# A change to a kernel

A Trainium2 kernel in raw Bass. Each change is traced through the code before it is run; then its result is given, and at the end why.

## The inputs

From the reference program:

~~~python
D_MODEL = 1024
BATCH = 1
SEQ = 256
DEPTH = 1
HEAD_DIM = 128
H_DELTA = D_MODEL // HEAD_DIM
DK_DELTA = HEAD_DIM
DV_DELTA = HEAD_DIM
CONV_WIDTH = 4
CHUNK = 64
H_DIFF = D_MODEL // HEAD_DIM
DH_DIFF = HEAD_DIM // 2
DV_DIFF = HEAD_DIM
Q_BLOCK = 128
N_BUCKETS = 32
MAX_DISTANCE = 128
N_EXPERTS = 32
TOP_K = 4
D_FF = D_MODEL
SWIGLU_LIMIT = 7.0
SWIGLU_ALPHA = 1.702
EXPERT_BLOCK = 256
EPS = 1e-6
W_DELTA_QK = H_DELTA * DK_DELTA
W_DELTA_V = H_DELTA * DV_DELTA
W_DIFF_QK = H_DIFF * 2 * DH_DIFF
W_DIFF_V = H_DIFF * DV_DIFF
CONV_CH = 2 * W_DELTA_QK + W_DELTA_V
IN_SPLITS = (W_DELTA_QK, W_DELTA_QK, W_DELTA_V, W_DELTA_V, H_DELTA, H_DELTA,
             W_DIFF_QK, W_DIFF_QK, W_DIFF_V, D_MODEL, D_MODEL)
D_IN = sum(IN_SPLITS)
kernel_name = 'hybrid_gdn_diffattn_moe_block'
_drawn_inputs = setup_inputs
def setup_inputs(seed: int = 0) -> dict:
    key = jax.random.key(seed)
    ks = jax.random.split(key, 24)
    def nrm(k, shape, scale):
        return scale * jax.random.normal(k, shape, jnp.float32)
    dt = jnp.exp(jax.random.uniform(ks[5], (DEPTH, H_DELTA), jnp.float32, math.log(1e-3), math.log(1e-1)))
    return {
        'x': nrm(ks[0], (BATCH, SEQ, D_MODEL), 1.0),
        'g_mix': 1.0 + nrm(ks[1], (DEPTH, D_MODEL), 0.02),
        'w_in': nrm(ks[2], (DEPTH, D_MODEL, D_IN), D_MODEL ** -0.5),
        'b_gate': nrm(ks[3], (DEPTH, 2, D_MODEL), 0.1),
        'conv_w': nrm(ks[4], (DEPTH, CONV_WIDTH, CONV_CH), CONV_WIDTH ** -0.5),
        'a_log': jnp.log(jax.random.uniform(ks[6], (DEPTH, H_DELTA), jnp.float32, 1.0, 16.0)),
        'dt_bias': dt + jnp.log(-jnp.expm1(-dt)),
        'g_delta_out': 1.0 + nrm(ks[7], (DEPTH, DV_DELTA), 0.02),
        'q_norm': 1.0 + nrm(ks[8], (DEPTH, DH_DIFF), 0.02),
        'k_norm': 1.0 + nrm(ks[9], (DEPTH, DH_DIFF), 0.02),
        'lambda_q1': nrm(ks[10], (DEPTH, DH_DIFF), 0.1),
        'lambda_k1': nrm(ks[11], (DEPTH, DH_DIFF), 0.1),
        'lambda_q2': nrm(ks[12], (DEPTH, DH_DIFF), 0.1),
        'lambda_k2': nrm(ks[13], (DEPTH, DH_DIFF), 0.1),
        'g_subln': 1.0 + nrm(ks[14], (DEPTH, DV_DIFF), 0.02),
        'rel_bias': nrm(ks[15], (N_BUCKETS, H_DIFF), 0.5),
        'w_o': nrm(ks[16], (DEPTH, D_MODEL, D_MODEL), D_MODEL ** -0.5),
        'g_ffn': 1.0 + nrm(ks[17], (DEPTH, D_MODEL), 0.02),
        'w_router': nrm(ks[18], (DEPTH, D_MODEL, N_EXPERTS), D_MODEL ** -0.5),
        'b_router': nrm(ks[19], (DEPTH, N_EXPERTS), 0.01),
        'w_up': nrm(ks[20], (DEPTH, N_EXPERTS, D_MODEL, 2 * D_FF), D_MODEL ** -0.5),
        'b_up': nrm(ks[21], (DEPTH, N_EXPERTS, 2 * D_FF), 0.02),
        'w_down': nrm(ks[22], (DEPTH, N_EXPERTS, D_FF, D_MODEL), D_FF ** -0.5),
        'b_down': nrm(ks[23], (DEPTH, N_EXPERTS, D_MODEL), 0.02),
    }
def setup_inputs(seed=0):
    import zlib
    import numpy as np
    out = dict(_drawn_inputs(seed))
    spreads = {}
    factors = {'lambda_q1': 5.385, 'b_up': 5.65, 'b_down': 6.483, 'g_delta_out': 3.145}
    for name, (base, spread) in spreads.items():
        noise = np.random.default_rng([zlib.crc32(name.encode()), seed]).standard_normal(out[name].shape)
        drawn = base * np.exp(spread * noise) if base else spread * noise
        out[name] = __import__('jax').numpy.asarray(drawn.astype(out[name].dtype))
    for name, factor in factors.items():
        out[name] = (out[name] * factor).astype(out[name].dtype)
    return out
~~~

## The kernel

This version passes the check below. Parts that the changes do not touch are left out, as marked.

~~~python
import math
from contextlib import ExitStack
import concourse.bass as bass
import numpy as np
from concourse import mybir
F32 = mybir.dt.float32
BF16 = mybir.dt.bfloat16
I32 = mybir.dt.int32
U32 = mybir.dt.uint32
ALU = mybir.AluOpType
ACT = mybir.ActivationFunctionType
AX_X = mybir.AxisListType.X
# ... lines 13 to 28 left out
def block_kernel(nc, x, g_mix, w_in, b_gate, conv_w, a_log, dt_bias, g_delta_out, q_norm, k_norm,
                 lambda_q1, lambda_k1, lambda_q2, lambda_k2, g_subln, rel_bias, w_o, g_ffn,
                 w_router, b_router, w_up, b_up, w_down, b_down, out):
    _, T, D = x.shape
    NB = T // P
    KC = D // P
    H = D // P
# ... lines 36 to 86 left out
    after = {}
# ... lines 88 to 90 left out
    put(1, ("vt", 0))
    put(2, ("nr", 1), ("vt", 1))
# ... lines 93 to 101 left out
    put(17, ("yt", 0), ("ktd", 0))
# ... lines 103 to 107 left out
    put(23, ("yt", 1))
    put(24, ("o0",))
    put(25, ("qs",))
# ... lines 111 to 129 left out
        after[i].sort(key=lambda it: {"aw": 0, "a2": 0, "grow": 1, "a1": 3}.get(it[0], 2))
# ... lines 131 to 148 left out
    USES_A = {"kq", "kt", "vt", "n2", "y1", "y2", "y3", "yt", "s1", "o0", "ks", "qs", "o1"}
    nA = {it: i for i, it in enumerate([it for it in sched if it[0] in USES_A])}
# ... lines 151 to 153 left out
    with ctx:
# ... lines 155 to 157 left out
        def sem(name):
            return ctx.enter_context(nc.semaphore(name))
# ... lines 160 to 188 left out
        Vp = heads_of(ring[:, 1, 0:2 * D])
# ... lines 190 to 193 left out
        kend = ring[:, 7, 2 * D:3 * D].rearrange("p (h j) -> p h j", h=H)
        S1 = ring[:, 7, 3 * D:].rearrange("p (h j) -> p h j", h=H)
        Y2 = [S1, kend]
# ... lines 197 to 238 left out
        OA_h = heads_of(buf_b[:, :])
# ... lines 240 to 245 left out
        psA = pb[:, 2:4, :].rearrange("p b (h j) -> p (b h) j", h=4)
# ... lines 247 to 251 left out
        m_dram = nc.dram_tensor("m_blocks", [64, 1024], F32)
        t_dram = nc.dram_tensor("t_blocks", [64, 1024], F32)
        at = [0]
        def small(n=16):
            at[0] += n
            return sm[:, at[0] - n:at[0]]
        def small_bh():
            return small(16).rearrange("p (b h) -> p b h", b=2)
        ba_a, beta, t1, t2, gg, gc, egc, bhat, kinv, qeps, so, rsd, odss, oss = (small_bh() for _ in range(14))
        kx, kw, ow, ox = (small_bh() for _ in range(4))
        kdec, negc, dtb, alog = (small(8) for _ in range(4))
        qs_, ks_, rq, rk, tq, tk = (small(32) for _ in range(6))
        ss, rr, rt2, lamc, lamv = small(2), small(2), small(2), small(2), small(4)
        mx, nmx, es, ers = (small(8).rearrange("p (i c) -> p i c", i=2) for _ in range(4))
        maxc, nrnd = small(1), small(1)
        gffn_pairs = small(8)
        ssx = small(4).rearrange("p (i b) -> p i b", i=2)
        ssp = small(4).rearrange("p (b n) -> p b n", b=2)
        conv_c = par[:, 0:96].rearrange("p (w t) -> p w t", w=4)
        gmix_c, gffn_c, qkn_c = par[:, 96:104], par[:, 104:112], small(1)
        kn_c = small(1)
        moe, moe2 = buf_a, buf_b
        xg = moe[:, 0:512].rearrange("p (c s) -> p c s", c=8)
        glu, lin = moe[:, 512:1024], moe[:, 1024:1536]
        sgm = moe[:, 1536:2048]
        act = lin
        xgt = sgm
        actT = moe2[:, 0:512].rearrange("p (j h s) -> p j h s", j=4, h=2)
        ys = moe2[:, 0:512]
        GT = moe2[:, 512:768]
        selg = moe2[:, 768:1024].rearrange("p (b s) -> p b s", b=2)
        sel = plan[:, 0:128].rearrange("p (b s) -> p b s", b=2)
        posm = plan[:, 128:448].rearrange("p (b c) -> p b c", b=2)
        gate4 = plan[:, 448:768].rearrange("p (b c) -> p b c", b=2)
        oh4 = late[:, 0:256].rearrange("p (b j e) -> p b j e", b=2, j=4)
        lg = late[:, 256:320].rearrange("p (b e) -> p b e", b=2)
        gat = late[:, 320:384].rearrange("p (b e) -> p b e", b=2)
        top8 = late[:, 384:400].rearrange("p (b e) -> p b e", b=2)
        idx8 = late[:, 400:416].rearrange("p (b e) -> p b e", b=2)
        wtop = late[:, 432:440].rearrange("p (b e) -> p b e", b=2)
        s4, t4 = late[:, 440:442], late[:, 442:444]
        chob = late[:, 448:480].bitcast(BF16).rearrange("p (b e) -> p b e", b=2)
        x1T = hT
        idx_u = idx8.bitcast(U32)
        s_x = [sem(f"x_half_loaded_{i}") for i in range(2)]
        s_par, s_small, s_rbld, s_wba = sem("params_loaded"), sem("small_and_lambdas_loaded"), sem("rel_bias_loaded"), sem("wba_loaded")
        s_rows = sem("gain_rows_loaded")
        s_gmx = sem("g_mix_loaded")
        s_piece = [sem(f"w_loaded_{i}") for i in range(3)]
        s_q = {q: sem(f"w_quarter_loaded_{q}") for q in ("B11", "B22", "B21")}
        s_tb, s_t3b, s_t, s_t3 = sem("growing_sum_begun"), sem("third_sum_begun"), sem("first_sum_added"), sem("third_sum_added")
        s_pool, s_dve, s_act = sem("pool_chain"), sem("dve_chain"), sem("act_chain")
        s_const = sem("identity_then_constants_built")
        s_bupld, s_bup, s_bgst = sem("b_up_loaded"), sem("b_up_split"), sem("b_up_terms_placed")
        s_t5st, s_t5 = sem("t5_rows_stored"), sem("t5_bias_loaded")
        s_ss, s_tr, s_xT, s_hT = sem("row_squares"), sem("transposes_done"), sem("scaled_xT_blocks_ready"), sem("hT_halves_then_their_sums_ready")
        s_w0, s_w1 = [sem(f"first_tile_half_loaded_{i}") for i in range(2)], sem("second_tile_then_own_line_loaded")
        s_rr = sem("rr_ready_then_turned_then_copied")
        s_ptr, s_parc = sem("g_mix_then_params_transposed"), sem("params_ready")
        s_pj, s_pjf = sem("projections_done"), sem("projections_taken")
        s_cf, s_tadd = sem("group_results_ready"), sem("quarter_added_by_vector")
        s_conv, s_sig, s_silu = sem("conv_done"), sem("conv_tanh_done"), sem("silu_done")
# ... lines 314 to 320 stand in the diff
        s_t0 = [sem(f"inverse_loaded_{b}") for b in range(NB)]
        s_off, s_s0 = sem("t0_zeroed_then_inverse_begun_then_m_diagonal_cleared"), sem("s0_ready")
        s_var, s_root = sem("variance_ready"), sem("inverse_root_ready")
        s_bar = sem("beta_a_rows_summed_then_copied")
        s_nrow, s_nt = sem("norm_rows_copied"), sem("norm_rows_turned_then_taken")
        s_sqp, s_red = sem("qd_kd_squared"), sem("qd_kd_reduced")
        s_kds = sem("kd_scaled")
        s_lam = sem("lambda_ready")
        s_lg, s_nm, s_ex = sem("logits_done"), sem("row_max_ready"), sem("exp_done")
        s_aw, s_atr, s_aT = sem("attn_weights_ready"), sem("attn_transposed"), sem("attnT_ready")
        s_od, s_ode = sem("attn_output_done"), sem("attn_output_taken")
        s_oap, s_oar = sem("oa_squared"), sem("oa_reduced")
        s_gs, s_gm, s_gd = sem("gate_tanh_done"), sem("gate_product_done"), sem("oa_factor_then_scaled_then_gain_product_done")
        s_mix, s_mtr, s_mixT = sem("mix_ready"), sem("mix_transposed"), sem("mixT_ready")
        s_wo, s_x1 = sem("w_o_product_done"), sem("x1_ready")
        s_lr, s_top, s_tex, s_cho = sem("router_logits_done"), sem("top_values_ready"), sem("top_exp_done"), sem("choice_ready")
        s_cs, s_plan = sem("positions_summed"), sem("route_plan_ready")
        s_ml, s_bdn, s_wrt = sem("moe_params_loaded"), sem("b_down_loaded"), sem("router_scaled")
        s_xtr1, s_x1T, s_xTl, s_zero, s_gpad = sem("x1_transposed"), sem("x1T_ready"), sem("last_x1T_quarters_ready"), sem("moe_tiles_zeroed"), sem("padded_gates_ready")
        s_sst = sem("x1_half_squares")
        s_x1q, s_xtrq = sem("last_x1_quarters_ready"), sem("last_x1_quarters_transposed")
        s_slab = [sem(f"slab_loaded_{i}") for i in range(PERIOD)]
        s_sused = sem("slabs_used")
        s_upb = sem("last_up_second_columns_loaded")
        s_dna = sem("last_but_one_down_second_half_loaded")
        s_dnb = [sem(f"last_down_row_{j}_loaded") for j in (2, 3)]
        s_sel, s_sele, s_selg = sem("token_selection_ready"), sem("bias_selection_ready"), sem("gate_selection_ready")
        s_gath0 = sem("first_half_of_first_tokens_gathered")
        s_gath, s_xgt, s_xtr = sem("tokens_gathered"), sem("gathered_rows_taken"), sem("gathered_transposed")
        s_xg, s_up0, s_up, s_glu, s_lin = sem("token_halves_ready"), sem("up_first_half_done"), sem("up_done"), sem("glu_ready"), sem("lin_ready")
        s_sgm, s_actv, s_actr, s_actT = sem("swiglu_sigmoid_done"), sem("act_ready"), sem("act_transposed"), sem("actT_ready")
        s_dn, s_ys, s_gtr, s_GT, s_comb = sem("down_done"), sem("ys_ready"), sem("gates_then_their_selections_transposed"), sem("GT_ready"), sem("expert_combined")
        s_mdve = sem("moe_dve_chain")
        s_fin, s_res, s_resa, s_out = sem("all_experts_summed"), sem("result_ready"), sem("result_ready_act"), sem("result_stored")
        block = ctx.enter_context(nc.Block())
        win = w_in[0]
        def w_piece(n):
            c = GROUPS[n // 2] + 512 * (n % 2)
            return win[:, c:c + 512].rearrange("(k p) n -> p k n", p=P)
        def w_quarter(g, q):
            k, n = q if g == Z else (int(q in ("B21", "B22")), int(q in ("B11", "B21")))
            return win[4 * P * k:4 * P * k + 4 * P, GROUPS[3 + g] + 512 * n:GROUPS[3 + g] + 512 * n + 512].rearrange("(k p) n -> p k n", p=P)
        def quarter_at(g, q):
            return quarter(g, q).rearrange("p (k n) -> p k n", k=4)
        def w_o_at(n, k):
            i, half = W_O_PLACES[(n, k)]
            return ring[:, i, 2 * D * half:2 * D * half + 2 * D].rearrange("p (k n) -> p k n", k=4)
        def w_o_quarter(n, k):
            return w_o[0][4 * P * k:4 * P * k + 4 * P, 512 * n:512 * n + 512].rearrange("(k p) n -> p k n", p=P)
        Z_LOADED, W_O_LOADED = {0: (2, 64), 1: (0, 80)}, {0: (1, 80), 1: (2, 96)}
        def turn_of(g):
            return SEVEN.index(g) + 1
        def results(g, n):
            return 5 * (turn_of(g) - 1) + n
        def group_out(g, k):
            b, n_ = OUTS[k]
            if g >= GA:
                return gate_out[k]
            return (qdt, kdt, vd, gz)[g][:, b, 512 * n_:512 * n_ + 512]
        def piece_at(n):
            return ring[:, w_place(n), :].rearrange("p (k n) -> p k n", n=512)
        def piece_count(n):
# ... lines 383 to 387 left out
        def _(sp):
# ... lines 389 to 403 left out
            def load(s):
                m = s % PERIOD
                if s == PERIOD - 1:
                    sp.dma_start(slot(s)[:, 2 * D:4 * D], slab(s)[:, 2 * D:4 * D]).then_inc(s_dnb[0], 16)
                    sp.sem_inc(s_dnb[1], 16)
# ... lines 409 to 418 left out
                else:
                    sp.dma_start(slot(s), slab(s)).then_inc(s_slab[m], 16)
                    if m == LAST_UP % PERIOD:
                        sp.sem_inc(s_upb, 16)
                    elif m == NEXT_DOWN % PERIOD:
                        sp.sem_inc(s_dna, 16)
                    elif m == LAST_DOWN % PERIOD:
                        sp.sem_inc(s_dnb[0], 16)
                        sp.sem_inc(s_dnb[1], 16)
            def front_dead(i):
                if i <= 1:
                    sp.wait_ge(s_psAf, nA[("o1",)] + 1)
                elif i == 2:
                    sp.wait_ge(s_psAf, nA[("o1",)] + 1)
# ... lines 433 to 482 left out
            sp.wait_ge(s_psAf, nA[("kq", 1, 1)] + 1)
# ... lines 484 to 570 left out
            def refill(j, r, e):
# ... lines 572 to 584 left out
                if j == LAST_UP % PERIOD:
                    sp.sem_inc(s_upb, 16)
                elif j == NEXT_DOWN % PERIOD:
                    sp.sem_inc(s_dna, 16)
                elif j == LAST_DOWN % PERIOD:
                    sp.sem_inc(s_dnb[0], 16)
                    sp.sem_inc(s_dnb[1], 16)
# ... lines 592 to 616 left out
        def _(pool):
# ... lines 618 to 641 left out
            pool.sem_inc(s_const, 1)
# ... lines 643 to 661 left out
            pool.sem_inc(s_bup, 1)
# ... lines 663 to 665 left out
            pool.sem_inc(s_off, 1)
# ... lines 667 to 686 left out
                pool.dma_start(quarter_at(g, "T3"), w_quarter(g, "B22"), accum_op=ALU.add).then_inc(s_t3, 16)
            pool.wait_ge(s_mst, 16 * 8)
            for b in range(NB):
                for d in range(4):
                    ins = pool.memset(Mt[32 * d:32 * d + 32, b, :, 32 * d:32 * d + 32], 0.0)
            ins.then_inc(s_off, 1)
            pool.wait_ge(s_off, 3)
            first_sum(KD)
            third_sum(KD)
            first_sum(VD)
            third_sum(VD)
            first_sum(GA)
            pool.wait_ge(s_psA, nA[("y3", 1)] + 1)
            pool.dma_start(gbias, b_gate.to_broadcast([P, 2, D])).then_inc(s_ml, 16)
            third_sum(GA)
            first_sum(GB)
            third_sum(GB)
            pool.wait_ge(s_mtr, 4)
            link(pool.memset(ys, 0.0))
            pool.memset(selg, 0.0).then_inc(s_zero, 1)
            for n_ in range(2):
                pool.dma_start(ys[64 * n_:64 * n_ + E, :], b_down[0][:, 512 * n_:512 * n_ + 512]).then_inc(s_bdn, 16)
        @block.scalar
        def _(act_e):
            sc = nc.scalar
            n = [0]
            def link(ins):
                n[0] += 1
                ins.then_inc(s_act, 1)
                act_e.wait_ge(s_act, n[0])
            act_e.dma_start(rows2[0:8, :], g_mix[0:1].rearrange("a (t p) -> (a t) p", p=P)).then_inc(s_gmx, 16)
            act_e.dma_start(par_rows[0:96, :], conv_w[0].rearrange("w (t p) -> (w t) p", p=P)).then_inc(s_par, 16)
            act_e.dma_start(rows2[8:16, :], g_ffn[0:1].rearrange("a (t p) -> (a t) p", p=P)).then_inc(s_par, 16)
            for i, src in enumerate((q_norm, k_norm)):
                for m in range(2):
                    act_e.dma_start(rows2[16 + i:17 + i, 64 * m:64 * m + 64], src[0:1, :]).then_inc(s_par, 16)
            act_e.wait_ge(s_const, 1)
            sc.activation(maxc, ident[:, 0:1], ACT.Sqrt)
            for i in range(2):
                act_e.wait_ge(s_x[i], 16)
                for b in range(NB):
                    sc.activation(xsq[:, b, 512 * i:512 * i + 512], xt[:, b, 512 * i:512 * i + 512], ACT.Square, accum_out=ssx[:, i, b:b + 1]).then_inc(s_ss, 1)
            def root(name, y, w):
                act_e.wait_ge(s_var, ROOTS.index(name) + 1)
                sc.activation(y, w, ACT.Sqrt).then_inc(s_root, 1)
            root("x", rr, rt2)
            act_e.wait_ge(s_rr, 2)
            sc.copy(rr_rows, pb[:, 7, P:P + T]).then_inc(s_rr, 1)
            def tok2(ap):
                return ap.rearrange("p (b j) -> p b j", b=2)
            def silu_out(t):
                return vT[:, t - 16, :].rearrange("p (b j) -> p b j", b=2) if t >= 16 else kqT[:, t % 8, :, t // 8, :]
            def conv_tanh(t):
                act_e.wait_ge(s_conv, t + 1)
                if t >= 3:
                    act_e.wait_ge(s_silu, t - 2)
                sc.activation(sg[:, t % 3, :], acc[:, t % 3, :], ACT.Tanh).then_inc(s_sig, 1)
            def square(t):
                act_e.wait_ge(s_silu, t + 1)
                if t >= 4:
                    act_e.wait_ge(s_nmm, t - 3)
                sc.activation(tok2(sqb[:, t % 4, :]), silu_out(t), ACT.Square).then_inc(s_sq, 1)
# ... lines 749 to 759 stand in the diff
            def take_turned_weights(h):
                act_e.wait_ge(s_atr, h + 1)
                if h >= 2:
                    act_e.wait_ge(s_od, h - 1)
                sc.copy(aT[h % 2], pb[:, 6, 0:3 * P].rearrange("p (k q) -> p k q", k=3)).then_inc(s_aT, 1)
            COPIED = {"P5": 0, "P1": 2, "P6": 3}
            USED = {"P3": 0, "P2": 1, "P4": 2}
            LAST_USED = {"P6": 0, "P3": 1, "P2": 2, "P4": 3}
            def use(g, k):
                b, n_ = OUTS[k]
                cols = slice(512 * n_, 512 * n_ + 512)
                if g == VD:
                    return
                act_e.wait_ge(s_cf, results(g, k + 2))
                if g == KD and k == 0:
                    act_e.wait_ge(s_red, 1)
                if g == KD:
                    sc.activation(sq_c[:, b, cols], group_out(g, k), ACT.Square).then_inc(s_sqp, 1)
                else:
                    sc.activation(gate_out[k], gate_out[k], ACT.Tanh, scale=0.5).then_inc(s_gs, 1)
            for it in sched:
                if it[0] == "tile":
                    t = it[1]
                    if t >= NRAW:
                        act_e.wait_ge(s_pj, t + 1)
                        act_e.wait_ge(s_pjf, t)
                        if t >= 3:
                            act_e.wait_ge(s_conv, t - 2)
                        sc.copy(raw[:, t % 3, :], pb[:, t % 2, 0:T]).then_inc(s_pjf, 1)
                    if t >= 1:
                        conv_tanh(t - 1)
                    if 2 <= t < 18:
# ... lines 792 to 805 stand in the diff
                        ins = sc.copy(ba_rows[b], pb[64 * b:64 * b + 2 * H, 6, 0:P])
                    ins.then_inc(s_bar, 1)
                elif it[0] == "nc":
                    act_e.wait_ge(s_nmm, 8 * it[1] + 8)
                    for b in range(NB):
                        ins = sc.copy(norm_rows[it[1]][b], pb[64 * b:64 * b + H, 7 - it[1], 0:P])
                    ins.then_inc(s_nrow, 1)
                elif it[0] == "bt":
                    act_e.wait_ge(s_bap, 1)
                    act_e.wait_ge(s_small, 16 * 6)
                    sc.activation(alog, alog, ACT.Exp)
                    sc.activation(t1, pb[:, 6, 384:416].rearrange("p (b n) -> p b n", b=2)[:, :, 0:H], ACT.Exp, scale=-1.0).then_inc(s_bact, 1)
                    act_e.wait_ge(s_bdve, 1)
                    link(sc.activation(t2, t2, ACT.Exp, scale=-1.0))
                    sc.activation(t2, t2, ACT.Ln, bias=1.0).then_inc(s_bact, 1)
                    act_e.wait_ge(s_lam, 1)
                    sc.activation(lamv[:, 0:2], lamv[:, 0:2], ACT.Exp).then_inc(s_lam, 1)
                elif it[0] == "gc":
                    act_e.wait_ge(s_gc, 1)
                    sc.activation(egc, gc, ACT.Exp).then_inc(s_bact, 1)
                elif it[0] == "E":
                    act_e.wait_ge(s_kdd, 1)
                    sc.activation(kdec, kdec, ACT.Exp).then_inc(s_kda, 1)
                    for b in range(NB):
                        act_e.wait_ge(s_dif, b + 1)
                        sc.activation(EP[:, b], EP[:, b], ACT.Exp).then_inc(s_dex, 1)
                elif it == ("nr", 0):
                    root("k", kinv, kw)
                elif it[0] == "nq":
                    root("qd", rq, tq)
                elif it[0] == "nk":
                    root("kd", rk, tk)
                elif it[0] == "os":
                    act_e.wait_ge(s_psAf, nA[(("o0",), ("o1",))[it[1]]] + 1)
                    sc.activation(S0[:, it[1]], OA_h[:, it[1]], ACT.Square).then_inc(s_oap, 1)
                elif it[0] == "osum":
                    root("oa", so, ow)
                elif it[0] == "osc":
                    act_e.wait_ge(s_gd, 1)
                    for h in range(H):
                        ins = sc.activation(OA_h[:, it[1], h], OA_h[:, it[1], h], ACT.Copy, scale=so[:, it[1], h:h + 1])
                    ins.then_inc(s_gd, 1)
                elif it[0] == "odn":
                    root(f"od{it[1]}", rsd[:, :, it[1]:it[2]], ow[:, :, it[1]:it[2]])
                elif it[0] == "a2":
                    take_turned_weights(it[1])
                elif it[0] == "n2":
                    takeA(it, Mt[:, it[1]])
                elif it[0] == "y2":
                    takeA(it, Y2[it[1]])
                elif it[0] == "s1":
                    takeA(it, S1)
                elif it[0] == "o0":
                    act_e.wait_ge(s_psB, 4)
                    takeA(it, OA_h[:, 0])
                elif it[0] == "qt":
                    b = it[1]
                    act_e.wait_ge(s_psB, nB[it] + 1)
                    sc.copy(atq[:, :, b * P:(b + 1) * P], psB).then_inc(s_psBf, 1)
                elif it[0] == "u":
                    _, g, name = it
                    if g not in SEVEN:
                        b, n_, hf = name
# ... lines 869 to 875 left out
                        elif hf:
                            if i >= 2:
                                act_e.wait_ge(s_gm, i - 1)
                            sc.activation(tmpg[i % 2], src, ACT.Tanh, scale=0.5)
# ... lines 880 to 883 left out
                    if name in COPIED and g < GA:
                        act_e.wait_ge(s_pj, done[(g, name)])
                        if name == "P5" and g == VD:
                            act_e.wait_ge(s_psA, nA[("vt", 1)] + 1)
# ... lines 888 to 923 left out
            def root_of_squares(b):
                act_e.wait_ge(s_var, ROOTS.index(f"r{b}") + 1)
                act_e.wait_ge(s_sst, 2 * b + 2)
                sc.activation(rt2[:, b:b + 1], ssp[:, b, 1:2], ACT.Sqrt, bias=ss[:, b:b + 1], scale=1.0 / D).then_inc(s_root, 1)
# ... lines 928 to 951 left out
            with act_e.Fori(0, nr) as r:
                with act_e.Fori(0, E) as e:
                    k = r * E + e
                    take_rows(k + 1)
                    for n_ in range(2):
                        act_e.wait_ge(s_glu, 2 * k + n_ + 3)
                        sc.activation(sgm[:, 256 * n_:256 * n_ + 256], glu[:, 256 * n_:256 * n_ + 256], ACT.Sigmoid, scale=ALPHA).then_inc(s_sgm, 1)
# ... lines 959 to 973 left out
        def _(dve):
# ... lines 975 to 998 left out
            dve.sem_inc(s_rr, 1)
# ... lines 1000 to 1012 left out
            dve.sem_inc(s_parc, 1)
# ... lines 1014 to 1017 left out
                return ap.rearrange("p (b j) -> p b j", b=2)
            def conv(t):
                if 0 < t < NRAW:
                    take_raw_tile(t)
                dve.wait_ge(s_pjf, t + 1)
                if t >= 3:
                    dve.wait_ge(s_silu, t - 2)
                a, src = acc[:, t % 3, :], raw[:, t % 3, :]
                tap = t ^ 8 if t < 16 else t
                link(v.tensor_scalar(a, src, conv_c[:, 3, tap:tap + 1], None, ALU.mult))
                for d in (1, 2, 3):
                    ins = v.scalar_tensor_tensor(out=a[:, d:], in0=src[:, 0:T - d], scalar=conv_c[:, 3 - d, tap:tap + 1], in1=a[:, d:], op0=ALU.mult, op1=ALU.add)
                    if d < 3:
                        link(ins)
                ins.then_inc(s_conv, 1)
                dve.wait_ge(s_conv, t + 1)
            def silu(t):
                dve.wait_ge(s_sig, t + 1)
                v.scalar_tensor_tensor(out=silu_out(t), in0=tok2(sg[:, t % 3, :]), scalar=1.0, in1=tok2(acc[:, t % 3, :]), op0=ALU.add, op1=ALU.mult).then_inc(s_silu, 1)
            def takeA(it):
                dve.wait_ge(s_psA, nA[it] + 1)
            def gate_product(g, k):
                b, n_ = OUTS[k]
                cols = slice(512 * n_, 512 * n_ + 512)
                dve.wait_ge(s_gs, 4 * (g - GA) + k + 1)
                src = gate_out[k]
                if g < GB:
                    v.scalar_tensor_tensor(out=gz[:, b, cols], in0=src, scalar=1.0, in1=gz[:, b, cols], op0=ALU.add, op1=ALU.mult).then_inc(s_gm, 1)
                else:
                    link(v.scalar_tensor_tensor(out=OD[:, b, cols], in0=src, scalar=1.0, in1=OD[:, b, cols], op0=ALU.add, op1=ALU.mult))
                    v.tensor_tensor(OD[:, b, cols], OD[:, b, cols], OA[:, b, cols], ALU.add).then_inc(s_mix, 1)
                    dve.sem_inc(s_gm, 1)
            def gate_bias(g, k):
                return gbias[:, g - GA, 512 * OUTS[k][1]:512 * OUTS[k][1] + 512]
            def take_with_bias(g, name, k):
                if g == GB:
                    dve.wait_ge(s_gm, 4 + k + 1)
                v.tensor_tensor(gate_out[k], pb[:, BANKS[g][name], :], gate_bias(g, k), ALU.add).then_inc(s_pjf, 1)
            def grow(g, q):
                dve.wait_ge(s_pj, done[(g, "P5" if q == "B22" else "P6")])
                dve.wait_ge(s_q[q], 16 * turn_of(g))
                v.tensor_tensor(quarter(g, "T"), quarter(g, "T"), quarter(g, q), ALU.add).then_inc(s_tadd, 1)
            def results_step(g, name):
                src = pb[:, BANKS[g][name], :]
                c22, c12, c11, c21 = (group_out(g, k) for k in range(4))
                dve.wait_ge(s_pj, done[(g, name)])
                if name == "P7":
                    dve.wait_ge(s_pjf, taken[(g, "P5")])
                    v.tensor_tensor(c22, c22, src, ALU.subtract).then_inc(s_cf, 1)
                elif name == "P6":
                    dve.wait_ge(s_cf, results(g, 1))
                    if g < GA:
                        dve.wait_ge(s_pjf, taken[(g, "P6")])
                    v.tensor_tensor(c22, c22, src if g >= GA else c21, ALU.subtract).then_inc(s_cf, 1)
                    if g >= GA:
                        if g == GB:
                            dve.wait_ge(s_gm, 8)
                        v.tensor_tensor(c12, gate_bias(g, 1), src, ALU.subtract)
                        link(v.tensor_tensor(c21, gate_bias(g, 3), src, ALU.add))
                elif name == "P3":
                    v.tensor_tensor(c12, src, c12 if g >= GA else c21, ALU.add if g >= GA else ALU.subtract).then_inc(s_cf, 1)
                elif name == "P2":
                    dve.wait_ge(s_pjf, taken[(g, "P1")])
# ... lines 1081 to 1086 stand in the diff
                    if it[1] >= 1:
                        silu(it[1] - 1)
                    if it[1] == 6:
                        dve.wait_ge(s_hT, 2)
                        link(v.tensor_tensor(SA1, A21, A22, ALU.subtract))
                    elif it[1] == 9:
                        link(v.tensor_tensor(SA2, SA1, A11, ALU.subtract))
                    elif it[1] == 12:
                        v.tensor_tensor(SA3, A11, A21, ALU.subtract)
                    elif it[1] == 15:
                        v.tensor_tensor(SA4, A12, SA2, ALU.add).then_inc(s_hT, 1)
                elif it[0] == "bt":
                    dve.wait_ge(s_bact, 1)
                    link(v.tensor_scalar(beta, t1, 1.0, None, ALU.add))
                    link(v.reciprocal(beta, beta))
                    psa = pb[:, 6, 384:416].rearrange("p (b n) -> p b n", b=2)[:, :, H:2 * H]
                    link(v.tensor_tensor(ba_a, psa, dtb[:, None, :].to_broadcast([P, NB, H]), ALU.add))
                    v.scalar_tensor_tensor(out=t2, in0=ba_a, scalar=-1.0, in1=ba_a, op0=ALU.mult, op1=ALU.max).then_inc(s_bdve, 1)
                    dve.wait_ge(s_small, 16 * 6)
                    link(v.tensor_tensor(lamrow[:, 0, :], lamrow[:, 0, :], lamrow[:, 1, :], ALU.mult))
                    link(v.tensor_tensor(lamrow[:, 2, :], lamrow[:, 2, :], lamrow[:, 3, :], ALU.mult))
                    v.tensor_reduce(lamv[:, 0:1], lamrow[:, 0, :], AX_X, ALU.add)
                    v.tensor_reduce(lamv[:, 1:2], lamrow[:, 2, :], AX_X, ALU.add).then_inc(s_lam, 1)
                    dve.wait_ge(s_bact, 2)
                    link(v.scalar_tensor_tensor(out=gg, in0=ba_a, scalar=0.0, in1=t2, op0=ALU.max, op1=ALU.add))
                    v.scalar_tensor_tensor(out=gg, in0=gg, scalar=-1.0, in1=alog[:, None, :].to_broadcast([P, NB, H]), op0=ALU.mult, op1=ALU.mult).then_inc(s_ug, 1)
                    dve.wait_ge(s_lam, 2)
                    link(v.tensor_tensor(lamc[:, 0:1], lamv[:, 1:2], lamv[:, 0:1], ALU.subtract))
                    link(v.tensor_scalar(lamc[:, 0:1], lamc[:, 0:1], -LAM_INIT, None, ALU.add))
                elif it[0] == "gc":
                    dve.wait_ge(s_gcp, 1)
                    v.tensor_copy(gc, pb[:, 6, 416:432].rearrange("p (b h) -> p b h", b=2)).then_inc(s_gc, 1)
                elif it[0] == "E":
                    dve.wait_ge(s_bact, 3)
                    dve.wait_ge(s_gc, 1)
                    v.tensor_scalar(negc, egc[:, 1, :], -1.0, None, ALU.mult)
                    dve.wait_ge(s_grow, 1)
                    dve.wait_ge(s_const, 2)
                    link(v.tensor_tensor(kdec, psG[:, 0:H, P - 1], gc[:, 0, :], ALU.subtract))
                    dve.sem_inc(s_kdd, 1)
                    for b in range(NB):
                        for h in range(H):
                            ins = v.scalar_tensor_tensor(out=EP[:, b, h], in0=psG[:, b * H + h], scalar=gc[:, b, h:h + 1], in1=negm, op0=ALU.subtract, op1=ALU.add)
                        ins.then_inc(s_dif, 1)
                elif it == ("nr", 0):
                    dve.wait_ge(s_nt, 1)
                    link(v.tensor_scalar(kx, pb[:, 7, 432:448].rearrange("p (b h) -> p b h", b=2), EPS, None, ALU.add))
                    link(v.reciprocal(kw, kx))
# ... lines 1135 to 1141 stand in the diff
                    dve.wait_ge(s_nt, 2)
                    v.tensor_scalar(qeps, pb[:, 6, 432:448].rearrange("p (b h) -> p b h", b=2), EPS, P * EPS, ALU.add, ALU.mult).then_inc(s_nt, 1)
                elif it[0] == "kq":
                    _, b, hf = it
                    takeA(it)
                    dve.wait_ge(s_dex, 2)
                    for i in range(4):
                        h = 4 * hf + i
                        ins = v.scalar_tensor_tensor(out=Mt[:, b, h], in0=psA2[:, i, 0], scalar=bhat[:, b, h:h + 1], in1=EP[:, b, h], op0=ALU.mult, op1=ALU.mult)
                    link(ins)
# ... lines 1152 to 1157 stand in the diff
                    for c in range(it[1], it[2]):
                        m_, k_ = 31 - c, c + 1
                        w = tmp32[:, 0:m_ * k_].rearrange("p (r s) -> p r s", s=k_)
                        link(v.tensor_tensor(w, M32[:, c, c + 1:32, None].to_broadcast([64, m_, k_]), Tc[:, c:c + 1, 0:k_].to_broadcast([64, m_, k_]), ALU.mult))
                        ins = v.tensor_tensor(Tc[:, c + 1:32, 0:k_], Tc[:, c + 1:32, 0:k_], w, ALU.subtract)
                        if c < 30:
                            link(ins)
                        else:
                            ins.then_inc(s_tc, 1)
                elif it == ("n2", 0):
                    for b in range(NB):
                        dve.wait_ge(s_t0[b], 16 * 4)
                        ins = v.transpose(S0[:, b].rearrange("p h j -> p (h j)"), T0[:, b].rearrange("p h j -> p (h j)"))
                    ins.then_inc(s_s0, 1)
                elif it[0] in ("y1", "y3"):
                    takeA(it)
                    v.tensor_tensor(Vp[:, it[1]], Vp[:, it[1]], psA, ALU.subtract if it[0] == "y1" else ALU.add).then_inc(s_psAf, 1)
                elif it[0] == "ks":
                    takeA(it)
                    for h in range(H):
                        ins = v.scalar_tensor_tensor(out=Vp[:, 1, h], in0=psA[:, h], scalar=negc[:, h:h + 1], in1=Vp[:, 1, h], op0=ALU.mult, op1=ALU.add)
                    ins.then_inc(s_psAf, 1)
                elif it[0] == "o1":
                    takeA(it)
                    v.tensor_tensor(OA_h[:, 1], OA_h[:, 1], psA, ALU.add).then_inc(s_psAf, 1)
                elif it[0] == "nq":
                    dve.wait_ge(s_sqp, 4)
                    v.tensor_reduce(qs_, buf_c[:, :].rearrange("p (g d) -> p g d", d=64), AX_X, ALU.add).then_inc(s_red, 1)
                    dve.wait_ge(s_red, 1)
                    link(v.tensor_scalar(qs_, qs_, 64.0 * EPS, None, ALU.add))
                    roots("qd", rq, qs_, tq)
                elif it[0] == "nk":
                    dve.wait_ge(s_sqp, 8)
                    v.tensor_reduce(ks_, buf_c[:, :].rearrange("p (g d) -> p g d", d=64), AX_X, ALU.add).then_inc(s_red, 1)
                    dve.wait_ge(s_red, 2)
                    link(v.tensor_scalar(ks_, ks_, 64.0 * EPS, None, ALU.add))
                    roots("kd", rk, ks_, tk)
                    for b in range(NB):
                        kv = kdt[:, b, :].rearrange("p (g d) -> p g d", d=64)
                        v.tensor_tensor(kv, kv, rk[:, 16 * b:16 * b + 16, None].to_broadcast([P, 16, 64]), ALU.mult).then_inc(s_kds, 1)
                elif it[0] == "ktd":
                    b = it[1]
                    dve.wait_ge(s_psB, nB[it] + 1)
                    v.tensor_scalar(atk[:, :, b * P:(b + 1) * P], psB, qkn_c, None, ALU.mult).then_inc(s_psBf, 1)
                elif it[0] == "os":
                    dve.wait_ge(s_oap, it[1] + 1)
                    v.tensor_reduce(oss[:, it[1], :], S0[:, it[1]], AX_X, ALU.add).then_inc(s_oar, 1)
                elif it[0] == "osum":
                    dve.wait_ge(s_oar, 2)
                    link(v.scalar_tensor_tensor(out=oss, in0=oss, scalar=1.0 / P, in1=qeps, op0=ALU.mult, op1=ALU.add))
                    roots("oa", so, oss, ow)
                    dve.sem_inc(s_gd, 1)
                elif it[0] == "odn":
                    lo, hi = it[1], it[2]
                    part = odss[:, :, lo:hi]
                    dve.wait_ge(s_ode, hi)
                    link(v.tensor_scalar(part, part, 1.0 / P, EPS, ALU.mult, ALU.add))
                    roots(f"od{lo}", rsd[:, :, lo:hi], part, ow[:, :, lo:hi])
                    if lo == 0:
                        dve.wait_ge(s_bup, 1)
                    for b in range(NB):
                        for h in range(lo, hi):
                            ins = v.scalar_tensor_tensor(out=OD_h[:, b, h], in0=OD_h[:, b, h], scalar=rsd[:, b, h:h + 1], in1=gsubr, op0=ALU.mult, op1=ALU.mult)
                    link(ins)
                elif it[0] == "oag":
                    dve.wait_ge(s_gd, 3)
                    for b in range(NB):
                        ins = v.tensor_tensor(OA_h[:, b], OA_h[:, b], gdor[:, None, :].to_broadcast([P, H, P]), ALU.mult)
# ... lines 1226 to 1339 left out
            def select(col):
                for b in range(NB):
                    v.tensor_scalar(sel[:, b, :], iota_s[:, 0:SLOTS], posm[:, b, col], rr[:, b:b + 1], ALU.is_equal, ALU.mult).then_inc(s_sel, 1)
# ... lines 1343 to 1360 left out
            for s_ in (s_glu, s_lin, s_actT):
                dve.sem_inc(s_, 2)
# ... lines 1363 to 1368 left out
            dve.sem_inc(s_ys, 1)
# ... lines 1370 to 1406 left out
        def _(pe):
# ... lines 1408 to 1440 left out
            def startA(it):
                if nA[it]:
                    pe.wait_ge(s_psAf, nA[it])
            def heads(it, lhs, rhs):
                startA(it)
                for h in range(H):
                    ins = mm(psA[:, h], lhs(h), rhs(h), start=True, stop=True)
                ins.then_inc(s_psA, 1)
            for it in sched:
# ... lines 1450 to 1472 left out
                elif it[0] == "u":
# ... lines 1474 to 1505 left out
                    elif name == "P1":
                        if g == GA:
                            pe.wait_ge(s_psAf, nA[("o1",)] + 1)
# ... lines 1509 to 1579 left out
                elif it[0] == "kq":
                    _, b, hf = it
                    startA(it)
                    if b == 0 and hf == 0:
                        pe.wait_ge(s_dif, NB)
# ... lines 1585 to 1588 left out
                    ins.then_inc(s_psA, 1)
                elif it[0] == "kt":
                    startA(it)
                    for h in range(H):
                        ins = nc.tensor.transpose(psA[:, h], kqT[:, h, 0, 0, :], ident)
                    ins.then_inc(s_psA, 1)
                elif it[0] == "vt":
# ... lines 1596 to 1598 left out
                    for h in range(H):
                        ins = nc.tensor.transpose(psA[:, h], vT[:, h, b * P:(b + 1) * P], ident)
                    ins.then_inc(s_psA, 1)
# ... lines 1602 to 1606 left out
                elif it[0] in ("y1", "y2"):
                    b = it[1]
                    heads(it, lambda h: Mt[:, b, h], lambda h: Vp[:, b, h])
# ... lines 1610 to 1612 left out
                elif it[0] == "yt":
                    b = it[1]
                    pe.wait_ge(s_s0, 1)
                    heads(it, lambda h: S0[:, b, h], lambda h: Vp[:, b, h])
                elif it[0] == "s1":
                    heads(it, lambda h: kend[:, h], lambda h: Vp[:, 0, h])
                elif it[0] == "o0":
                    heads(it, lambda h: EP[:, 0, h], lambda h: Vp[:, 0, h])
                elif it[0] == "ks":
                    heads(it, lambda h: kqT[:, h, 1, 0, :], lambda h: S1[:, h])
                elif it[0] == "qs":
                    heads(it, lambda h: kqT[:, h, 1, 1, :], lambda h: S1[:, h])
                elif it[0] == "o1":
                    heads(it, lambda h: EP[:, 1, h], lambda h: Vp[:, 1, h])
                elif it[0] in ("qt", "ktd"):
# ... lines 1628 to 1637 left out
                    ins.then_inc(s_psB, 1)
# ... lines 1639 to 1784 left out
            def expert(k, half, arrived, last):
# ... lines 1786 to 1792 left out
                for c, n_ in UP_ORDER:
# ... lines 1794 to 1807 left out
                    if last and (c, n_) == (1, 1):
                        pe.wait_ge(s_xg, 2 * k + 2)
                        pe.sem_inc(s_gath, 1)
                        pe.wait_ge(s_ys, k + 1)
                        combine().then_inc(s_comb, 1)
                    elif last and (c, n_) == (3, 1):
                        pe.wait_ge(s_xgt, k + 3)
                        pe.sem_inc(s_xtr, 2)
# ... lines 1816 to 1878 left out
~~~

## The check

Each version is built for the chip and then run in the instruction-level simulator with its race detector on. The run must end, and the outputs must be finite and agree with the reference within bounds. A version can fail by a data race, a semaphore race, a deadlock, NaN or inf, wrong values, a read of memory that it has not written, or a refusal by the build. The simulator fills memory that was never written with NaN and refuses most reads of bytes that still belong to an earlier tile.

## Change 1, to the kernel above

~~~diff
--- before.py
+++ after.py
@@ -314,7 +314,7 @@
         s_sq, s_nmm = sem("norm_squares_ready"), sem("norm_sums_done")
         s_bap, s_bact, s_bdve = sem("beta_a_projected"), sem("beta_a_act_steps"), sem("beta_a_dve_steps")
         s_ug, s_gcp, s_gc, s_grow = sem("g_ready"), sem("gc_summed"), sem("gc_ready"), sem("gc_rows_turned")
-        s_kdd, s_kda, s_dif, s_dex = sem("kdec_difference_then_key_factors"), sem("kdec_ready"), sem("decay_difference"), sem("decay_ready")
+        s_kdd, s_kda, s_dif, s_dex = sem("kdec_difference"), sem("kdec_ready"), sem("decay_difference"), sem("decay_ready")
         s_psA, s_psAf = sem("psA_steps_done"), sem("psA_steps_taken")
         s_psB, s_psBf = sem("psB_steps_done"), sem("psB_steps_taken")
         s_mst, s_m32, s_tc = sem("m_stored"), sem("m_blocks_loaded_then_inverse_stored"), sem("inverse_blocks_ready")
@@ -749,11 +749,6 @@
             def takeA(it, dst, src=psA):
                 act_e.wait_ge(s_psA, nA[it] + 1)
                 sc.copy(dst, src).then_inc(s_psAf, 1)
-            def per_head(it, dst, col):
-                act_e.wait_ge(s_psA, nA[it] + 1)
-                for h in range(H):
-                    ins = sc.activation(dst[:, h], psA[:, h], ACT.Copy, scale=col[:, h:h + 1])
-                ins.then_inc(s_psAf, 1)
             def mix_taken(b, n_):
                 act_e.wait_ge(s_mtr, 2 * b + n_ + 1)
                 sc.copy(mixT[:, 4 * n_:4 * n_ + 4, b * P:(b + 1) * P], pb[:, 6 + n_, :].rearrange("p (c t) -> p c t", c=4)).then_inc(s_mixT, 1)
@@ -792,14 +787,6 @@
                         square(t - 2)
                 elif it[0] == "kt":
                     conv_tanh(23)
-                    act_e.wait_ge(s_kdd, 2)
-                    per_head(it, kend, kdec)
-                elif it[0] == "vt":
-                    per_head(it, Vp[:, it[1]], kinv[:, it[1], :])
-                elif it[0] == "yt":
-                    per_head(it, Vp[:, it[1]], bhat[:, it[1], :])
-                elif it[0] == "qs":
-                    per_head(it, OA_h[:, 1], egc[:, 1, :])
                 elif it[0] == "ba":
                     act_e.wait_ge(s_bar, 1)
                     for b in range(NB):
@@ -1081,6 +1068,11 @@
                     v.tensor_tensor(c11, src, c11, ALU.add).then_inc(s_cf, 1)
                 elif name == "P4":
                     v.tensor_tensor(c21, src, c21, ALU.add).then_inc(s_cf, 1)
+            def per_head(it, dst, col):
+                dve.wait_ge(s_psA, nA[it] + 1)
+                for h in range(H):
+                    ins = v.tensor_scalar(dst[:, h], psA[:, h], col[:, h:h + 1], None, ALU.mult)
+                ins.then_inc(s_psAf, 1)
             for it in sched:
                 if it[0] == "tile":
                     conv(it[1])
@@ -1135,7 +1127,6 @@
                     link(v.tensor_tensor(bhat, beta, kw, ALU.mult))
                     roots("k", kinv, kx, kw)
                     link(v.tensor_tensor(kinv, kinv, kx, ALU.mult))
-                    dve.sem_inc(s_kdd, 1)
                 elif it[0] == "grow":
                     grow(it[1], it[2])
                 elif it == ("nr", 1):
@@ -1152,6 +1143,15 @@
                     v.tensor_tensor(EP[:, b, 4 * hf:4 * hf + 4], EP[:, b, 4 * hf:4 * hf + 4], psA2[:, :, 1], ALU.mult).then_inc(s_psAf, 1)
                 elif it[0] == "kt":
                     silu(23)
+                    dve.wait_ge(s_kda, 1)
+                    per_head(it, kend, kdec)
+                elif it[0] == "vt":
+                    per_head(it, Vp[:, it[1]], kinv[:, it[1], :])
+                elif it[0] == "yt":
+                    per_head(it, Vp[:, it[1]], bhat[:, it[1], :])
+                elif it[0] == "qs":
+                    dve.wait_ge(s_psB, 4)
+                    per_head(it, OA_h[:, 1], egc[:, 1, :])
                 elif it[0] == "sb":
                     dve.wait_ge(s_m32, 16)
                     dve.wait_ge(s_off, 2)
~~~

### Trace

1. Hunks in diff order.
   - `s_kdd` gets another name string; the semaphore itself is unchanged.
   - The scalar-engine `per_head` (reads `psA`, banks 2 and 3; increments `s_psAf`) goes.
   - The scalar branches `kt` (partly), `vt`, `yt` and `qs` go, with `wait_ge(s_kdd, 2)`.
   - A vector `per_head` appears, built on `tensor_scalar` with a [P,1] column.
   - The second `dve.sem_inc(s_kdd, 1)` in `("nr", 0)` goes.
   - Vector branches are added: `kt` writes `kend` behind `s_kda >= 1`; `vt` and `yt` write `Vp[:, b]`; `qs` writes `OA_h[:, 1]` behind `s_psB >= 4`.

2. `s_kdd` counts. One increment remains, `dve.sem_inc(s_kdd, 1)` after the linked `kdec` subtraction. The printed waiter left is scalar `E`, `act_e.wait_ge(s_kdd, 1)`. The wait for 2 left together with its increment. Whether a left-out line waits on `s_kdd` cannot be read; the printed ones balance.

3. Legality. `v.tensor_scalar(dst[:, h], psA[:, h], col[:, h:h + 1], None, ALU.mult)` has one PSUM tensor input, an SBUF pointer scalar and an SBUF output. The Trainium skill's PSUM page lets VectorE read PSUM and limits it to one PSUM tensor input. `psA[:, h]` is [128,128], as are `kend[:, h]`, `Vp[:, b, h]` and `OA_h[:, 1, h]`. Columns come from fp32-style `small` views: `kdec[:, 0:8]`, `kinv[:, b, :]`, `bhat[:, b, :]`, `egc[:, 1, :]`. The product is the one `ACT.Copy` with `scale` gave.

4. Is `kdec` ready at `kt`? It is written by the vector subtraction, then by the scalar Exp with `.then_inc(s_kda, 1)`. That is the only printed increment, and vector `kt` waits `s_kda >= 1`. Head 0 reads `kdec[:, 0:1]`, head 7 `kdec[:, 7:8]`, all behind it.

5. Are the other columns ready, given that one engine does not make its own writes visible by program order?
   - `bhat`: `link(v.tensor_tensor(bhat, beta, kw, ALU.mult))`.
   - `kinv`: `link(v.tensor_tensor(kinv, kinv, kx, ALU.mult))`.
   - `egc`: scalar Exp increments `s_bact`; vector `E` waits `s_bact >= 3`.
   The order of `("nr", 0)` against `kt` follows from the old code: scalar `kt` needed `s_kdd` 2, which needed `roots("k")`, which needed scalar `root("k")` in the same list. Had `nr` come after `kt`, that version would have hung. So the columns precede `kt`; `vt` after it in `nA` follows too if scheduled as placed.

6. `s_psAf` now gets more increments from the vector engine. Could a wait be met by the wrong one? PE does `pe.wait_ge(s_psAf, nA[it])` before each step, and each taker waits `s_psA >= nA[it] + 1`. With `nA = n`, the taker starts only after n takes finished, so increments from the two engines are totally ordered. The increment sits on head 7 only; VectorE is strict FIFO. Each removed scalar increment has exactly one vector replacement: `kt`, two `vt`, two `yt`, `qs`.

7. `Vp` chain. `vt` writes `Vp[:, b]`; `y1` reads and rewrites it after `takeA`. PE's `y1` started after the `vt` take was counted, so vector `y1` sees completed bytes although no `link` stands between. `yt` overwrites `Vp[:, b]` after `s_psA` reports that PE finished reading it. `ks` also modifies `Vp[:, 1]`, through the same chain.

8. `kend` aliases `Y2[1]`. Vector `kt` writes it, PE `s1` reads it, scalar `y2` for block 1 writes it. All are `psA` steps, so the chain orders both write-after-write and write-after-read, in whichever order they are scheduled. Earlier users of ring slot 7: PE's earlier instructions come before its `kt` transposes. The calls that load the part of that slot where `kend` lies are in left-out lines.

9. `OA_h[:, 1]` lies in `buf_b`. Scalar `o0` waits `s_psB >= 4`, and that used to cover the scalar `qs`. Vector `qs` repeats the wait. Moreover its `psA` step starts only after the scalar `o0` take, so everything the scalar engine had done by then is ordered too. `o1` adds to `OA_h[:, 1]` after the `qs` take is counted through PE.

10. Did later scalar work rest on the removed waits? `VD` `P5` has its own `wait_ge(s_psA, nA[("vt", 1)] + 1)`. `os` for block 1 waits the `o1` take. `n2`, `y2`, `s1` and `o0` wait on their own `psA` count. No printed scalar access loses its guard.

11. Could the vector queue now block in a cycle? At `kt`, `silu(23)` needs scalar `conv_tanh(23)`, still in scalar `kt` and free of other new waits. Then `psA` needs the preceding takes. At `qs`, `s_psB` 4 was already required by scalar `o0`, which PE's `qs` needs; so the fourth `psB` step precedes PE's `qs`. PE, scalar and vector all walk `sched` in order, and the new waits point at the same or earlier items. A scalar wait on a vector item, such as `wait_ge(s_red, 1)` in `use`, could lengthen the chain if that item came later; the placement of `nq` is left out, so that stays a small risk.

12. PSUM collision: the vector reads banks 2 and 3 only between PE's `psA` finish and the next `startA`; `GA` `P1` waits the `o1` take. Nothing printed reads them concurrently.

13. No fault was found. The riskiest new access is the vector read of the scalar-written `kdec`, closed by `dve.wait_ge(s_kda, 1)`; next is the write of `OA_h[:, 1]`, closed by `dve.wait_ge(s_psB, 4)` and the `psA` chain. The forecast is a pass, with residual risk in the left-out schedule.

Verdict before the run: it passes the check (chance of passing: 88 in 100).

### Result

The version passed the check. It also gave the right result on a Trainium2 chip.

## Why change 1 passed

A near version deadlocked:

~~~text
DeadlockException: Deadlock detected!
simulate(): machine quiescent with 16 timeline(s) still parked — deadlock:
  core 0 I-1640: parked on SemWait { wait: SyncWait { sync_type: semaphore, id: 138, ant_name: Some("projections_taken"), wait_mode: sem_ge_imm, wait_value: Some(12), wait_reg: None }, receive_overhead_ns: 11 }
  core 0 I-2955: parked on SemWait { wait: SyncWait { sync_type: semaphore, id: 138, ant_name: Some("projections_taken"), wait_mode: sem_ge_imm, wait_value: Some(12), wait_reg: None }, receive_overhead_ns: 12 }
[cut]
~~~

From that version to this one:

~~~diff
--- before.py
+++ after.py
@@ -315,5 +315,5 @@
         s_bap, s_bact, s_bdve = sem("beta_a_projected"), sem("beta_a_act_steps"), sem("beta_a_dve_steps")
         s_ug, s_gcp, s_gc, s_grow = sem("g_ready"), sem("gc_summed"), sem("gc_ready"), sem("gc_rows_turned")
-        s_kdd, s_kda, s_dif, s_dex = sem("kdec_difference_then_key_factors"), sem("kdec_ready"), sem("decay_difference"), sem("decay_ready")
+        s_kdd, s_kda, s_dif, s_dex = sem("kdec_difference"), sem("kdec_ready"), sem("decay_difference"), sem("decay_ready")
         s_psA, s_psAf = sem("psA_steps_done"), sem("psA_steps_taken")
         s_psB, s_psBf = sem("psB_steps_done"), sem("psB_steps_taken")
@@ -1116,4 +1116,5 @@
                     dve.wait_ge(s_const, 2)
                     link(v.tensor_tensor(kdec, psG[:, 0:H, P - 1], gc[:, 0, :], ALU.subtract))
+                    dve.sem_inc(s_kdd, 1)
                     for b in range(NB):
                         for h in range(H):
~~~

The change moves `per_head` from the scalar to the vector engine and drops the second `s_kdd` increment and its `act_e.wait_ge(s_kdd, 2)`. The easiest break is removing one increment too many. Scalar `E` still waits `act_e.wait_ge(s_kdd, 1)`, and `dve.sem_inc(s_kdd, 1)` after the linked `kdec` subtraction meets it. The deciding rule comes from the code: a remaining wait needs its remaining increment.

The near version lacks that line, and with the `("nr", 0)` increment gone too, no printed increment of `s_kdd` is left. The scalar queue then likely stops at `E`, so `s_kda`, `s_dex` and its later `s_pjf` increments never come. The message shows two instructions parked on `projections_taken` at 12. That semaphore is `s_pjf`, which the scalar queue also increments after its `raw` copies, so this is likely a downstream symptom. The printed part does not show the scalar wait on `s_kdd` itself.

In this version the moved reads are also covered. `dve.wait_ge(s_kda, 1)` orders the scalar Exp of `kdec` before its vector read. `kinv` and `bhat` end in `link`, and `dve.wait_ge(s_bact, 3)` covers `egc`. Each take waits on `s_psA`, PE waits on `s_psAf`, and `qs` repeats `s_psB >= 4`.

The trace in hindsight. The forecast was right. Step 2 decided it: one `s_kdd` increment against the remaining wait for 1, which is the balance the near version breaks. Step 6 counts six moved takes (`kt`, two `vt`, two `yt`, `qs`), and the recount agrees. Step 5 rested on the left-out schedule for "if scheduled as placed". Step 8's loads into ring slot 7 and step 11's placement of `nq` also rested on left-out lines. The pass settles those doubts for the simulator: no deadlock and no race was reported. The chip run gave the right result. Step 13 ranked the read of `kdec` as riskiest. Its guard is real, but the near version, which deadlocked, lacks only the `s_kdd` increment that feeds the same chain.

To carry over. When consumers move to another engine and a shared counting semaphore loses its later increment, match every remaining wait on it to a remaining increment. Then check that each operand written by the engine left behind, here `kdec` and `egc`, has a wait on the new engine.
